# A change to a kernel

A Trainium2 kernel in raw Bass. Each change is traced through the code before it is run; then its result is given, and at the end why.

## The inputs

From the reference program:

~~~python
D_MODEL = 1024
BATCH = 1
SEQ = 1024
DEPTH = 1
MIX_DIM = D_MODEL
RWKV_HEADS = 8
RWKV_HEAD_DIM = 64
RWKV_DIM = RWKV_HEADS * RWKV_HEAD_DIM
LORA_W = 64
LORA_A = 64
LORA_G = 128
DIFF_HEADS = 4
DIFF_HEAD_DIM = 64
DIFF_DIM = DIFF_HEADS * 2 * DIFF_HEAD_DIM
RWKV_COLS = 3 * RWKV_DIM + LORA_W + LORA_A + LORA_G
DIFF_COLS = 3 * DIFF_DIM
IN_COLS = RWKV_COLS + DIFF_COLS
Q_BLOCK = 128
D_FF = 2816
CONV_WIDTH = 3
DECAY_SCALE = math.exp(-0.5)
RWKV_LN_EPS = 64e-5
NORM_EPS = 1e-6
SUBLN_EPS = 1e-5
NEG_INF = -1e30
CHUNK = 64
HEAD_DIM = 64
H_FOX = 8
H_CHK = 8
W_FOX = H_FOX * HEAD_DIM
W_CHK = H_CHK * HEAD_DIM
LEFT_CHUNKS = 8
MAX_REL = 128
N_REL = 2 * MAX_REL + 1
N_BRANCH = 2
D_FF_2 = 4 * D_MODEL
EPS = 1e-6
NEG = -1e30
N_IN = 3 * W_FOX + H_FOX + 3 * W_CHK + N_BRANCH * D_MODEL
SPLITS = tuple(np.cumsum([W_FOX, W_FOX, W_FOX, H_FOX, W_CHK, W_CHK, W_CHK]).tolist())
_drawn_inputs = setup_inputs
def setup_inputs(seed=0):
    out = dict(first_inputs(seed))
    for name, value in second_inputs(seed + 1).items():
        if name != "x":
            out[name + "_2"] = value
    return out
def setup_inputs(seed=0):
    import zlib
    import numpy as np
    out = dict(_drawn_inputs(seed))
    spreads = {}
    factors = {'k_k': 8.0,
     'ln_x_b': 5.452,
     'lambda_q1': 8.0,
     'conv_b': 3.24,
     'norm1_2': 8.0,
     'rel_bias_2': 3.632,
     'norm2_2': 4.076,
     'final_norm_2': 2.673}
    for name, (base, spread) in spreads.items():
        noise = np.random.default_rng([zlib.crc32(name.encode()), seed]).standard_normal(out[name].shape)
        drawn = base * np.exp(spread * noise) if base else spread * noise
        out[name] = __import__('jax').numpy.asarray(drawn.astype(out[name].dtype))
    for name, factor in factors.items():
        out[name] = (out[name] * factor).astype(out[name].dtype)
    return out
~~~

## The kernel

This version passes the check below. Parts that the changes do not touch are left out, as marked.

~~~python
import math
from contextlib import ExitStack
import numpy as np
import concourse.bass as bass
from concourse import mybir
F32 = mybir.dt.float32
F32R = mybir.dt.float32r
ALU = mybir.AluOpType
ACT = mybir.ActivationFunctionType
AX_X = mybir.AxisListType.X
P = 128
T = 1024
D = 1024
KT = D // P
TT = T // P
HALF = 512
# ... lines 17 to 21 left out
FF_TILES = D_FF // P
FF2_TILES = 4096 // P
IN_TILES = 26
# ... lines 25 to 61 left out
DOWN1 = FF_TILES // 2
# ... lines 63 to 66 left out
        self.sem, self.names, self.at = sem, names, 0
# ... lines 68 to 71 left out
    def done(self, instruction, name):
        assert self.names[self.at % len(self.names)] == name, (name, self.names[self.at % len(self.names)])
        self.at += 1
        instruction.then_inc(self.sem, 1)
    def wait(self, eng, name, j):
        eng.wait_ge(self.sem, j * len(self.names) + (len(self.names) + self.index[name] + 1))
# ... lines 78 to 82 left out
def build_program(nc, a, out):
    ctx = ExitStack()
    with ctx:
        base = 16512
        KB = 1024
        def at(name, offset_kb, shape, dt=F32):
            return nc.alloc_sbuf_tensor_at(name, shape, dt, offset=base + int(offset_kb * KB))
# ... lines 90 to 93 left out
        xh = at("xh", 0, [P, KT, T], F32R)
        xl = at("xl", 32, [P, KT, T], F32R)
# ... lines 96 to 101 left out
        spread_odd = at("spread_odd", 207, [P, P])
        ones = at("ones", 207.5, [P, 32])
        headones = at("headones", 206.25, [P, P])
# ... lines 105 to 110 stand in the diff
        y = at("y", 112, [P, KT, T])
        xin = at("xin", 112, [P, TT, D])
        shifted = at("shifted", 148, [P, T + 8])
# ... lines 114 to 125 left out
        dh_last = at("dh_last", 0, [P, 2, D], F32R)
        dl_last = at("dl_last", 8, [P, 2, D], F32R)
# ... lines 128 to 144 left out
        def bank2(slot):
            return ps[:, 2 * slot:2 * slot + 2, :]
        residual = dram("residual", (KT, P, T))
# ... lines 148 to 208 left out
        osb1 = [at("osb1_0", 156.25, [P, TT, P]), at("osb1_1", 200, [P, TT, P])]
        pbuf1 = at("pbuf1", 161.25, [P, 3, 2, T])
        ost1 = at("ost1", 128, [P, 2, HALF], F32R)
        ost1_lo = at("ost1_lo", 140, [P, 2, HALF], F32R)
        sq_out = at("sq_out", 102, [P, P])
        negmax1 = at("negmax1", 102.5, [P, TT, 2])
        rowsum1 = at("rowsum1", 102.625, [P, TT, 2])
        weight1 = at("weight1", 102.75, [P, TT])
        osq1 = at("osq1", 102.875, [P, TT])
        hs1 = at("hs1", 165, [P, 2, T], F32R)
        ls1 = at("ls1", 173, [P, 2, T], F32R)
        hs = at("hs", 120, [P, 2, T], F32R)
        ls = at("ls", 128, [P, 2, T], F32R)
        qs2 = at("qs2", 88, [P, 2, T], F32R)
# ... lines 223 to 244 left out
        src_ready = sem("src_ready")
        src_stored = [sem(f"src_stored{s}") for s in range(2)]
        x_hi = sem("x_hi")
        x_sq = sem("x_sq")
        x_lo = sem("x_lo")
# ... lines 250 to 259 left out
        evac_done = sem("evac_done")
# ... lines 261 to 265 left out
        def col(name, i, n=1):
            return cols[:, COL[name] + i:COL[name] + i + n]
# ... lines 268 to 284 left out
        def unit_products(pe, n, s, ready=None, first=False, x=None, before=None):
            hi, lo = x or (xh, xl)
            pe.wait_ge(w_lo, n + 1)
            if not first:
                pe.wait_ge(evac_done, n - 1)
            for kt in range(KT):
                if before is not None:
                    before(kt)
                if ready is not None:
                    pe.wait_ge(x_lo, ready + kt + 1)
# ... lines 295 to 303 left out
        def square_act(act, q, tile):
            if q >= 2:
                act.wait_ge(ss_done, q - 1)
            nc.scalar.activation(sq[:, q % 2, :], tile, ACT.Square).then_inc(x_sq, 1)
# ... lines 308 to 315 left out
        def square_sum_pe(pe, q):
            if q and q % KT == 0:
                pe.wait_ge(stat_root, q // KT)
            pe.wait_ge(x_sq, q + 1)
            quarter_sums(sq[:, q % 2, :], q % KT == 0, q % KT == KT - 1).then_inc(ss_done, 1)
        def post_sums_pe(pe, q):
# ... lines 322 to 324 left out
            pe.wait_ge(x_sq, q + KT)
            quarter_sums(sq[:, 1, :], False, True).then_inc(ss_done, 1)
        spread = bank2(3)
        def spread_pe(pe, k):
            pe.wait_ge(rstd_ready, k + 1)
            for w, half in ((spread_even, 0), (spread_odd, 1)):
                for r in range(2):
                    mm = nc.tensor.matmul(ps[:, 6 + r, half * T // 4:(half + 1) * T // 4], w[ROWS[r], :], root[ROWS[r], :],
# ... lines 333 to 337 left out
        def square_sum_dve(dve, q):
            dve.wait_ge(x_sq, q + 1)
            if q % KT == 0:
                if q:
                    dve.wait_ge(stat_root, q // KT)
                nc.vector.tensor_copy(ss[:, :], sq[:, q % 2, :]).then_inc(ss_done, 1)
            else:
# ... lines 345 to 358 stand in the diff
                square_sum_dve(dve, q)
        def apart(eng):
            eng.sem_inc(marks, 1)
        def stat_root_act(act, k):
            act.wait_ge(ss_done, KT * (k + 1))
            nc.scalar.activation(root[:, :], ps[:, STAT_BANK, 0:T // 4], ACT.Sqrt, bias=small[:, 0:1], scale=1.0 / D)\
                .then_inc(stat_root, 1)
        def stat_reciprocal(dve, k):
            dve.wait_ge(stat_root, k + 1)
            nc.vector.reciprocal(root[:, :], root[:, :]).then_inc(rstd_ready, 1)
        def paced_units(pe, n, s, r0, q0, k):
            def products(u, kt):
                t = (s + u) % 2
                return three_products(2 * t, wh[:, t, kt, :], wl[:, t, kt, :], xh[:, kt, :], xl[:, kt, :],
                                      kt == 0, kt == KT - 1)
            for kt in range(KT):
                square_sum_pe(pe, q0 + kt)
                if kt == 0:
                    pe.wait_ge(w_lo, n + 1)
                    pe.wait_ge(evac_done, n - 1)
                pe.wait_ge(x_lo, r0 + kt + 1)
                mm = products(0, kt)
                if kt == 3:
                    pe.wait_ge(w_lo, n + 2)
                    pe.wait_ge(evac_done, n)
# ... lines 384 to 431 left out
        out_act = Steps(sem("out_act"), ["square", "root", "ln0", "ln1", "hi"])
        out_dve = Steps(sem("out_dve"), ["sum", "mean", "center", "var", "rr", "norm", "gate0", "gate1"])
        out_pool = Steps(sem("out_pool"), ["lo"])
# ... lines 435 to 443 left out
        def prepare_pe(pe, j, what):
            mm = nc.tensor.matmul
            if what == "lora0" or what == "lora1":
# ... lines 447 to 457 left out
                elif h == 1:
# ... lines 459 to 467 left out
        def scores_of_block(pe, j, b):
            if b == 0:
# ... lines 470 to 477 stand in the diff
                    t = slice(b * P + r * CHUNK, b * P + (r + 1) * CHUNK)
                    ins = tile64(ps[ROWS[r], 4 * hh + 2 * g, i * P:(i + 1) * P], bt[ROWS[hh], t],
# ... lines 480 to 784 left out
        def ln_act(act, j):
            for h in range(2):
                out_pe.wait(act, f"tY{h}", j)
                out_act.done(fn_act(y_mix[:, h * HALF:(h + 1) * HALF], ps[:, out_bank(j) + 4 * h, :], ACT.Identity,
                                    bias=col("ln_x_b", j), scale=col("ln_x_w", j)), f"ln{h}")
# ... lines 790 to 849 left out
        def prepare_dve(dve, j, what):
            tt, stt = nc.vector.tensor_tensor, nc.vector.scalar_tensor_tensor
            done = pre_dve.done
            k = rkv_of(j, 1)
            if what == "sum":
                pre_act.wait(dve, "w1", j)
                pre_act.wait(dve, "Pi", j - 1)
                pre_sum.done(nc.vector.tensor_tensor_scan(css[:, :], chunk_mask[:, :], sg[:, :], 0.0, ALU.mult, ALU.add), "css")
                pre_sum.wait(dve, "css", j)
                pre_sum.done(tt(sg[:, :], css[:, :], sg[:, :], ALU.subtract), "cp")
            elif what == "clamp":
                pre_root.wait(dve, "r1", j)
                done(nc.vector.tensor_scalar(kb[:, :], kb[:, :], 1e-12, None, ALU.max), "clamp")
                pre_dve.wait(dve, "clamp", j)
            elif what[:2] == "rc":
                part = kb[:, int(what[2]) * (T // 4):(int(what[2]) + 1) * (T // 4)]
                done(nc.vector.reciprocal(part, part), what)
            elif what == "keys":
                pre_dve.wait(dve, "rc3", j)
                pre_norm.wait(dve, "n1", j)
                done(stt(out=kk[:, :], in0=k, scalar=col("k_k", j), in1=kb[:, :], op0=ALU.mult, op1=ALU.mult), "kk")
                pre_dve.wait(dve, "kk", j)
                pre_act.wait(dve, "a1", j)
                done(tt(kb[:, :], kk[:, :], iclr[:, :], ALU.mult), "kb")
            elif what == "mixed":
                pre_dve.wait(dve, "kb", j)
                done(nc.vector.tensor_scalar(iclr[:, :], iclr[:, :], 1.0, col("k_a", j), ALU.subtract, ALU.mult), "ka")
                pre_dve.wait(dve, "ka", j)
                done(stt(out=k, in0=iclr[:, :], scalar=1.0, in1=k, op0=ALU.add, op1=ALU.mult), "km")
            elif what == "decayed":
                pre_act.wait(dve, "Pp", j)
                rw_pe.wait(dve, "SK1", j - 1)
                rw_dve.wait(dve, "G1", j - 1)
                done(stt(out=ar[:, :, 0, :], in0=blocks(kk[:, :]), scalar=-1.0, in1=blocks(sg[:, :]), op0=ALU.mult,
                         op1=ALU.mult), "A")
                done(tt(ar[:, :, 1, :], blocks(rkv_of(j, 0)), blocks(dec[:, :]), ALU.mult), "R")
                pre_pool.wait(dve, "Kh", j - 1)
                done(tt(bt[:, :], kb[:, :], dec_inv[:, :], ALU.mult), "Bt")
            else:
                pre_dve.wait(dve, "km", j)
                done(tt(ktl[:, :], k, dec_inv[:, :], ALU.mult), "Kt")
                rw_pool.wait(dve, "pcI", j - 1)
                done(nc.vector.tensor_copy(pc[:, 0:T // CHUNK], dec[:, CHUNK - 1:T:CHUNK]), "pc")
        def scores_dve(dve, j):
            tt = nc.vector.tensor_tensor
# ... lines 895 to 928 left out
        def gate_dve(dve, j):
            for h in range(2):
                out_pe.wait(dve, f"gate{h}", j)
                out_act.wait(dve, f"ln{h}", j)
                part = slice(h * HALF, (h + 1) * HALF)
                out_dve.done(nc.vector.tensor_tensor(y_mix[:, part], ps[:, out_bank(j) + 4 * h, :], y_mix[:, part], ALU.mult),
                             f"gate{h}")
        def center_dve(dve, j):
            tt = nc.vector.tensor_tensor
# ... lines 938 to 957 left out
        def rwkv_dve(dve, j):
            tt = nc.vector.tensor_tensor
# ... lines 960 to 1013 left out
        def key_ends_pool(pool, j):
            tt = nc.gpsimd.tensor_tensor
# ... lines 1016 to 1021 left out
        def prepare_pool(pool, j):
            tt = nc.gpsimd.tensor_tensor
# ... lines 1024 to 1033 left out
        def rwkv_pool(pool, j):
            tt = nc.gpsimd.tensor_tensor
# ... lines 1036 to 1084 left out
        def d1_names():
            pe, act, dve = ["tv00", "s00", "tv01", "s01"], ["vt00", "vt01", "ex000", "ex001"], ["sl0", "mx000", "mx001"]
            for b in range(HEADS1 + 1):
                if b < HEADS1:
                    act.append(f"sc{b}0")
                    dve += [f"rl{b}0", f"w{b}0"]
                if b:
                    dve.append(f"os{b - 1}7")
# ... lines 1093 to 1099 stand in the diff
                dve += [f"mx{b}1{m}" for m in range(2)] + [f"pb{b}0"]
                for n in range(TT):
                    more = n + 2 < TT
                    if more:
# ... lines 1104 to 1110 stand in the diff
                        dve += [f"mx{b}{n + 2}{m}" for m in range(2)]
                    pe += [f"t{b}{n}{g}" for g in groups1(n)]
                    act.append(f"pt{b}{n}0")
# ... lines 1114 to 1119 left out
                        dve.append(f"os{b}{n - 1}")
                    if n in (2, 3) and b:
                        dve.append(f"lo{b - 1}{n - 2}")
# ... lines 1123 to 1128 stand in the diff
                        act.append(f"sq{b}{n - 1}")
                    if n == TT - 1 and b + 1 < HEADS1:
                        pe += [f"tv{b + 1}0", f"s{b + 1}0", f"tv{b + 1}1"]
# ... lines 1132 to 1137 left out
        d1_pe, d1_act, d1_dve = (Steps(sem(name), names)
                                 for name, names in zip(("d1_pe", "d1_act", "d1_dve"), d1_names()))
# ... lines 1140 to 1152 left out
        def stage1_free(eng, u):
            if u == 0:
                eng.wait_ge(src_stored[1], 16 * 4)
# ... lines 1156 to 1159 left out
        def d1_program_pe(pe):
# ... lines 1161 to 1163 left out
            def fill(count):
                for _ in range(count):
# ... lines 1166 to 1168 left out
                    kt, part, h = k // 6, k % 6 // 2, k % 2
                    if k == 0:
                        pe.wait_ge(w_lo, n + 1)
                        pe.wait_ge(evac_done, n if u < 12 else n - 1)
# ... lines 1173 to 1179 left out
            def bank_free(use):
                for steps, name in turned[0]:
                    steps.wait(pe, name, 0)
                turned[0] = use
            def scores(b, n):
                if n == 0:
                    pe.wait_ge(d1_loaded, 160 * (b + 1))
                if n:
                    d1_dve.wait(pe, f"mx{b}{n - 1}1", 0)
                elif b:
                    d1_dve.wait(pe, f"mx{b - 1}{TT - 1}1", 0)
# ... lines 1191 to 1200 left out
            def turn_values(b, h):
                bank_free([(d1_act, f"vt{b}{h}")])
# ... lines 1203 to 1206 left out
            def turn(b, n, g):
                d1_dve.wait(pe, f"pb{b}{n}", 0)
                bank_free([(d1_dve if g else d1_act, f"pt{b}{n}{g}")])
                for k in range(4 * g, min(4 * g + 4, n + 1)):
                    ins = nc.tensor.transpose(ps[:, 4, (k - 4 * g) * P:(k - 4 * g + 1) * P],
# ... lines 1212 to 1218 stand in the diff
                d1_pe.done(ins, f"to{b}{h}")
            def output(b, n):
                d1_act.wait(pe, f"pt{b}{n}0", 0)
                if n >= 4:
                    d1_dve.wait(pe, f"pt{b}{n}1", 0)
                d1_act.wait(pe, f"vt{b}1", 0)
                if n:
                    d1_dve.wait(pe, f"os{b}{n - 1}", 0)
                elif b:
                    d1_dve.wait(pe, f"os{b - 1}{TT - 1}", 0)
# ... lines 1229 to 1235 left out
            pe.wait_ge(evac_done, FIRST1)
# ... lines 1237 to 1265 left out
            d1_dve.wait(pe, f"os{b}{TT - 1}", 0)
# ... lines 1267 to 1273 left out
        def d1_program_act(act):
            fn = nc.scalar.activation
            def values(b):
                for h in range(2):
# ... lines 1278 to 1280 left out
                    d1_act.done(fn(vt1[b % 2][:, 4 * h:4 * h + 4, :], ps[:, 4, :], ACT.Copy), f"vt{b}{h}")
            def exps(b, n):
                size = (n + 1) * P
                for m in range(2):
                    d1_dve.wait(act, f"mx{b}{n}{m}", 0)
                    part = pbuf1[:, (TT * b + n) % 3, m, 0:size]
                    d1_act.done(fn(part, part, ACT.Exp, scale=-1.0, bias=negmax1[:, n, m:m + 1],
                                   accum_out=rowsum1[:, n, m:m + 1]), f"ex{b}{n}{m}")
            def scale(b, n):
                part = pbuf1[:, (TT * b + n) % 3, 0, 0:(n + 1) * P]
                d1_dve.wait(act, f"rl{b}{n}", 0)
                d1_act.done(fn(part, part, ACT.Copy, scale=rowsum1[:, n, 0:1]), f"sc{b}{n}")
            def square(b, n):
                d1_dve.wait(act, f"os{b}{n}", 0)
                if n or b:
                    d1_act.wait(act, f"sq{b}{n - 1}" if n else f"sq{b - 1}{TT - 1}", 0)
                d1_act.done(fn(sq_out[:, :], osb1[b % 2][:, n, :], ACT.Square, accum_out=osq1[:, n:n + 1]), f"sq{b}{n}")
            def root(b):
                d1_act.wait(act, f"sq{b}{TT - 1}", 0)
                d1_act.done(fn(osq1[:, :], osq1[:, :], ACT.Sqrt, bias=small[:, 3:4], scale=1.0 / P), f"root{b}")
            def output(b, h):
                d1_pe.wait(act, f"to{b}{h}", 0)
                act.wait_ge(parked1_stored, 32 * b)
                d1_act.done(fn(ost1[:, h, :], ps[:, 4, :], ACT.Copy, scale=small[:, 4:5]), f"ot{b}{h}")
            def store(b):
                d1_act.wait(act, f"ot{b}1", 0)
                act.dma_start(parked1[b, 0], ost1[:, :, :].bitcast(F32).rearrange("p h n -> p (h n)"))\
                    .then_inc(parked1_stored, 16)
                d1_dve.wait(act, f"lo{b}1", 0)
# ... lines 1310 to 1313 left out
            for b in range(HEADS1):
                scale(b, 0)
# ... lines 1316 to 1360 left out
        def d1_program_dve(dve):
            tt, stt = nc.vector.tensor_tensor, nc.vector.scalar_tensor_tensor
            shifts = []
            def slope(b):
                if b:
                    d1_dve.wait(dve, f"mx{b - 1}{TT - 1}1", 0)
# ... lines 1367 to 1369 left out
            def maxima(b, n):
# ... lines 1371 to 1373 left out
                if step >= 3:
                    ob, on = divmod(step - 3, TT)
                    d1_pe.wait(dve, f"t{ob}{on}{on // 4}", 0)
                d1_dve.wait(dve, f"sl{b}", 0)
# ... lines 1378 to 1382 left out
            def inverse(b, n):
                d1_act.wait(dve, f"ex{b}{n}1", 0)
                d1_dve.done(nc.vector.reciprocal(rowsum1[:, n, :], rowsum1[:, n, :]), f"rl{b}{n}")
                d1_dve.wait(dve, f"rl{b}{n}", 0)
                d1_dve.done(tt(weight1[:, n:n + 1], rowsum1[:, n, 1:2], small[:, 2:3], ALU.mult), f"w{b}{n}")
            def combine(b, n):
                d1_act.wait(dve, f"sc{b}{n}", 0)
                d1_dve.wait(dve, f"w{b}{n}", 0)
                p = pbuf1[:, (TT * b + n) % 3, :, 0:(n + 1) * P]
                d1_dve.done(stt(out=p[:, 0, :], in0=p[:, 1, :], scalar=weight1[:, n:n + 1], in1=p[:, 0, :],
                                op0=ALU.mult, op1=ALU.add), f"pb{b}{n}")
            def output(b, n):
                d1_pe.wait(dve, f"o{b}{n}", 0)
                d1_dve.done(nc.vector.tensor_copy(osb1[b % 2][:, n, :], ps[:, 5, n % 4 * P:n % 4 * P + P]), f"os{b}{n}")
            def normed(b):
# ... lines 1398 to 1406 stand in the diff
                                in1=ost1[:, h, :].bitcast(F32), op0=ALU.mult, op1=ALU.subtract), f"lo{b}{h}")
            def evac(u):
# ... lines 1409 to 1411 left out
                elif u == 12:
                    d1_pe.wait(dve, f"o{HEADS1 - 1}{TT - 1}", 0)
                elif u:
                    dve.wait_ge(stage_ready, u)
                nc.vector.tensor_tensor(shifted_of(u), bank2(fill_slot(u)), rstd[:, :], ALU.mult)\
                    .then_inc(evac_done, 1)
# ... lines 1418 to 1420 left out
            def shift(count=None):
                for u in shifts[:count]:
                    tile = ORDER1[FIRST1 + u]
                    dve.wait_ge(evac_done, FIRST1 + u + 1)
# ... lines 1425 to 1437 left out
                    stt(out=stage1[:, u % 2, :], in0=diff_t[:, :], scalar=col("mu_shift", tile),
# ... lines 1439 to 1445 left out
            for b in range(HEADS1):
                inverse(b, 0)
                if b:
                    output(b - 1, TT - 1)
# ... lines 1450 to 1457 stand in the diff
                        maxima(b, n + 2)
                    if n >= 4:
# ... lines 1460 to 1462 left out
                        d1_dve.done(nc.vector.tensor_copy(pt1[:, n % 2, HALF:HALF + size], ps[:, 4, 0:size]), f"pt{b}{n}1")
                    if n:
                        output(b, n - 1)
                    if n in (2, 3) and b:
# ... lines 1467 to 1472 stand in the diff
                    if n == TT - 1 and b + 1 < HEADS1:
                        slope(b + 1)
# ... lines 1475 to 1478 left out
            normed(b)
# ... lines 1480 to 1483 left out
            for what in ("clamp", "rc0", "rc1", "rc2", "rc3", "sum"):
                prepare_dve(dve, 0, what)
# ... lines 1486 to 1493 stand in the diff
        def d1_loads(sp, b):
            if b:
# ... lines 1496 to 1659 left out
        def a2_program_pe(pe):
# ... lines 1661 to 1663 left out
            def fill(count):
                for _ in range(count):
# ... lines 1666 to 1668 left out
                    kt, part, h = k // 6, k % 6 // 2, k % 2
# ... lines 1670 to 1722 left out
            def outputs(b, pair):
# ... lines 1724 to 1731 left out
                for kb in range(old[0], new[-1] + 1):
                    lo = 0 if kb in old else P
                    hi = 2 * P if kb in new else P
# ... lines 1735 to 1771 left out
        def a2_program_act(act):
            fn = nc.scalar.activation
# ... lines 1774 to 1779 left out
            def exps(b, n):
                size = P * len(keys_of(b, n))
                for m in range(2):
                    a2_dve.wait(act, f"mx{b}{n}{m}", 0)
                    part = pbuf[:, (TT * b + n) % 3, m, 0:size]
                    a2_act.done(fn(part, part, ACT.Exp, scale=-1.0, bias=negmax2[:, n, m:m + 1],
                                   accum_out=rowsum2[:, n, m:m + 1]), f"ex{b}{n}{m}")
# ... lines 1787 to 1794 left out
            def store(b, h):
                part = slice(h * HALF, (h + 1) * HALF)
# ... lines 1797 to 1839 left out
        def a2_program_dve(dve):
            def maxima(b, n):
# ... lines 1842 to 1844 left out
                if step >= 3:
                    ob, on = divmod(step - 3, TT)
# ... lines 1847 to 1866 left out
            def low(b, h):
                a2_act.wait(dve, f"ot{b}{h}", 0)
                if b < PAIRS - 1:
                    dve.wait_ge(parked_stored[h], 32 * b)
                    lo, hi = ost_lo[:, h, :], ost[:, h, :]
                else:
                    part = slice(h * HALF, (h + 1) * HALF)
                    lo, hi = xl[:, b, part], xh[:, b, part]
# ... lines 1875 to 1887 left out
            for b in range(PAIRS):
                maxima(b, 1)
                for n in range(TT):
# ... lines 1891 to 1894 left out
                    for m in range(2):
                        part = pbuf[:, (TT * b + n) % 3, m, 0:size]
# ... lines 1897 to 1971 left out
        down_added = sem("down_added")
# ... lines 1973 to 2001 left out
        def post_add(dve, k, kt, gain, r0, q0):
# ... lines 2003 to 2005 left out
            dve.wait_ge(x_lo, r0 + kt - 1)
            dve.wait_ge(x_sq, q0 + kt - 1)
            dve.wait_ge(src_stored[s], 16 * ((r0 + kt) // 2))
# ... lines 2009 to 2018 left out
        def post_norm_act(act, k, r0, q0, pre_gain):
            for kt in range(KT):
                prep_act(act, r0 + kt, q0 + kt, pre_gain, (added, KT * k + kt + 1))
                act.dma_start(residual[kt], src[:, kt % 2, :]).then_inc(src_stored[kt % 2], 16)
        def post_norm_loads(sp, k):
            for s in range(2):
                sp.wait_ge(src_stored[s], 16 * 4 * (k + 1))
            for kt in range(KT):
                if kt >= 2:
                    sp.wait_ge(added, KT * k + kt - 1)
                sp.dma_start(hres[:, kt % 2, :], residual[kt]).then_inc(h_loaded[kt % 2], 16)
# ... lines 2030 to 2041 left out
        def split_last_hi(act, d, units):
            act.wait_ge(d_loaded, 16 * d + 16)
            act.wait_ge(mm_done, units)
            nc.scalar.activation(dh_last[:, :, :], draw[:, :, :], ACT.Copy).then_inc(d_hi, 1)
        def split_last_lo(pool, d):
# ... lines 2047 to 2070 stand in the diff
                                        lo[:, kt, :], kt == 0, kt == 1)
                mm.then_inc(down_done, 1)
        def turn_residual(pe, kt):
# ... lines 2074 to 2077 left out
            elif kt == 1:
# ... lines 2079 to 2090 left out
        def last_down_add(dve, d):
            dve.wait_ge(gain_loaded, 16)
            for m in range(TT + 1):
                if m < TT:
                    dve.wait_ge(down_done, KT * d + m + 2)
                    nc.vector.tensor_tensor(y[:, m, :], bank2(2 + m % 2), y[:, m, :], ALU.add).then_inc(down_added, 1)
                if m:
                    t = m - 1
                    dve.wait_ge(out_root, m)
                    nc.vector.reciprocal(token_rstd[:, t:t + 1], token_ss[:, t:t + 1]).then_inc(out_rstd, 1)
# ... lines 2101 to 2104 left out
        def token_roots_act(act, d):
            for m in range(TT):
                act.wait_ge(down_added, KT * d + m + 2)
# ... lines 2108 to 2110 left out
                nc.scalar.activation(token_ss[:, m:m + 1], token_ss[:, m:m + 1], ACT.Sqrt, bias=small[:, 0:1],
                                     scale=1.0 / D).then_inc(out_root, 1)
        def add_one(dve, d, m):
            dve.wait_ge(down_done, KT * d + m + 2)
            nc.vector.tensor_tensor(y[:, m, :], bank2(2 + m % 2), y[:, m, :], ALU.add).then_inc(down_added, 1)
# ... lines 2116 to 2121 left out
        def y_squares_act(act, d, q0):
            for m in range(KT):
                act.wait_ge(down_added, KT * d + m + 2)
                square_act(act, q0 + m, y[:, m, :])
        ff1_act = Steps(sem("ff1_act"), [f"{x}{t}" for t in range(2) for x in ("cg", "cv", "ge", "h")])
        ff1_dve = Steps(sem("ff1_dve"), [f"{x}{t}" for t in range(2) for x in ("ag", "bg", "av", "bv", "m", "l")])
        ff2_act = Steps(sem("ff2_act"), [f"h{t}" for t in range(2)])
        ff2_dve = Steps(sem("ff2_dve"), [f"{x}{t}" for t in range(2) for x in ("r", "l")])
        def ff1_dve_chunk(dve, c, par, d=None, last=None):
# ... lines 2131 to 2173 left out
        def ff1_act_chunk(act, c, par, last=False, begun=False):
            for t in range(2):
                if t and not last:
                    split_down_hi(act, c)
                for r, x in enumerate("gv"):
# ... lines 2179 to 2189 left out
                    ff1_act.done(nc.scalar.activation(cb[:, r, :], ub[:, r, 2:T + 2], ACT.Identity,
                                                      scale=col_at("conv_w", 2 * 2 * FF_TILES + tile),
                                                      bias=col_at("conv_b", tile)), f"c{x}{t}")
# ... lines 2193 to 2200 left out
        def ff2_dve_chunk(dve, c, par, d=None, last=None):
# ... lines 2202 to 2225 left out
        def ff2_act_chunk(act, c, par, last=False, first=False):
            for t in range(2):
# ... lines 2228 to 2234 left out
                ff2_dve.wait(act, f"r{t}", c)
                act.wait_ge(down_done, KT * (DOWN1 - 1 + c) + 1)
# ... lines 2237 to 2243 left out
        def _(sp):
# ... lines 2245 to 2267 left out
            def lora_weights(j):
                pre_pe.wait(sp, "i1", j - 1)
                sp.dma_start(lora_w[0:64, :], a["w_decay_up"][:, j * P:(j + 1) * P]).then_inc(lora_w_ready, 16)
                sp.dma_start(lora_w[64:128, :], a["w_iclr_up"][:, j * P:(j + 1) * P]).then_inc(lora_w_ready, 16)
# ... lines 2272 to 2278 left out
                out_pe.wait(sp, "gate1", j - 1)
                sp.dma_start(gate_w[:, :], a["w_gate_up"][:, j * P:(j + 1) * P]).then_inc(gate_w_ready, 16)
# ... lines 2281 to 2291 stand in the diff
            gate_weights(RWKV_TILES - 1)
            d1_reload(sp)
# ... lines 2294 to 2299 left out
            with sp.Fori(0, DOWN1 - 1) as c:
# ... lines 2301 to 2304 left out
            c = DOWN1 - 1
# ... lines 2306 to 2310 left out
            sp.wait_ge(down_done, KT * DOWN1 + 1)
            post_norm_loads(sp, 1)
            sp.wait_ge(x_lo, 17)
            sp.dma_start(small[0:FOX_HEADS, 5:6], a["forget_bias"]).then_inc(fa_loaded, 16)
# ... lines 2315 to 2376 left out
            gain = a["final_gain"]
# ... lines 2378 to 2390 left out
        def _(pool):
# ... lines 2392 to 2454 left out
            pool.wait_ge(x_lo, 16)
# ... lines 2456 to 2466 left out
            pool.wait_ge(x_lo, 24)
# ... lines 2468 to 2495 left out
            split_last_lo(pool, DOWN1 + DOWN2 - 1)
        @block.scalar
        def _(act):
            for steps in (pre_act, pre_root, sc_act, rw_act, out_act, d1_act, a2_act, ff1_act,
                          ff2_act):
                steps.start(act)
            act.wait_ge(cols_ready, 16)
            nc.scalar.activation(small[:, 4:5], col("diff_subln", 0), ACT.Copy, scale=1.0 - LAM_INIT)\
# ... lines 2504 to 2507 left out
            for kt in range(KT):
                s = kt % 2
# ... lines 2510 to 2516 stand in the diff
                s = u % 2
                split_hi(act, u + 2, s)
                act.wait_ge(evac_done, u + 1)
# ... lines 2520 to 2533 left out
            for kt in range(KT):
# ... lines 2535 to 2538 left out
                nc.scalar.activation(y[:, kt, :], bank2(n % 2), ACT.Copy).then_inc(evac_done, 1)
                act.wait_ge(evac_done, n + 1)
# ... lines 2541 to 2563 left out
            nc.scalar.activation(fa_abs[:, :], fa_abs[:, :], ACT.Exp, scale=-1.0).then_inc(fa_act, 1)
            act.wait_ge(fa_act, 2)
            nc.scalar.activation(fa_abs[:, :], fa_abs[:, :], ACT.Ln, bias=ones[0:FOX_HEADS, 0:1]).then_inc(fa_act, 1)
# ... lines 2567 to 2569 left out
            for u in range(QKV2):
                k = u % 2
                split_hi(act, U_QKV2 + 2 + u, (U_QKV2 + k) % 2)
                act.wait_ge(evac_done, U_QKV2 + 1 + u)
# ... lines 2574 to 2606 left out
        def _(pe):
# ... lines 2608 to 2615 left out
            for kt in range(KT + 2):
                if kt < KT:
                    if kt % 4 == 0:
                        pe.wait_ge(x_loaded[kt // 4], 16 * TT // 2)
                    if kt >= 2:
                        pe.wait_ge(src_ready, kt - 1)
# ... lines 2622 to 2626 left out
                if k >= 0:
# ... lines 2628 to 2630 left out
                    pe.wait_ge(x_lo, k + 1)
                    mm = three_products(0, wh[:, 0, k, :], wl[:, 0, k, :], xh[:, k, :], xl[:, k, :], k == 0, k == KT - 1)
            mm.then_inc(mm_done, 1)
            pe.wait_ge(src_ready, KT)
# ... lines 2635 to 2652 left out
            def up_chunk(c, h):
                for k in range(4):
                    if k == 2:
                        down_products(pe, ff1_dve, c - 1, c - 1, h)
                    unit_products(pe, U_UP + 4 * c + k, k % 2)
            with pe.Fori(0, DOWN1 // 2 - 1) as i:
                for h in range(2):
                    up_chunk(2 * i + 1 + h, h)
            up_chunk(DOWN1 - 2, 0)
# ... lines 2662 to 2668 stand in the diff
            unit_products(pe, U_QKV2 + 1, U_FA % 2)
            with pe.Fori(1, QKV2 // 2) as i:
                for k in range(2):
                    unit_products(pe, U_QKV2 + 2 * i + k, (U_QKV2 + k) % 2)
            a2_program_pe(pe)
            for m in range(KT):
# ... lines 2675 to 2677 left out
                pe.wait_ge(evac_done, n - 1 if m else n)
                for kt in range(KT):
                    if m == 0 and kt < PAIRS - 1:
                        pe.wait_ge(park_loaded[kt], 32)
                    elif m == 0:
                        a2_dve.wait(pe, f"xl{PAIRS - 1}1", 0)
# ... lines 2684 to 2700 left out
            token_products(pe, ff2_dve, 0, DOWN1, 0)
            unit_products(pe, U_UP2 + 3, (U_UP2 + 3) % 2)
            def chunk(c, h):
                for k in range(2):
                    if k:
                        token_products(pe, ff2_dve, c - 1, DOWN1 - 1 + c, h)
# ... lines 2707 to 2709 left out
                for h in range(2):
                    chunk(2 * i + 1 + h, h)
            c = DOWN2 - 1
# ... lines 2713 to 2719 stand in the diff
                          ff2_dve):
                steps.start(dve)
            dve.sem_inc(down_added, 1)
# ... lines 2723 to 2740 left out
            nc.vector.tensor_copy(small[:, 2:3], ps[:, 4, 0:1]).then_inc(lam_dve, 1)
            dve.wait_ge(cols_ready, 16)
            for kt in range(KT + 1):
# ... lines 2744 to 2758 stand in the diff
                stage1_free(dve, u)
                if u < 4:
                    nc.vector.scalar_tensor_tensor(out=stage1[:, k, :], in0=bank2(k), scalar=0.125, in1=rstd[:, :],
                                                   op0=ALU.mult, op1=ALU.mult).then_inc(evac_done, 1)
                else:
                    nc.vector.tensor_tensor(stage1[:, k, :], bank2(k), rstd[:, :], ALU.mult).then_inc(evac_done, 1)
# ... lines 2765 to 2773 left out
            for s in range(2):
                dve.wait_ge(src_stored[s], 16 * 8)
# ... lines 2776 to 2791 left out
            for s in range(2):
                dve.wait_ge(src_stored[s], 16 * 12)
            nc.vector.tensor_tensor(fa[:, :], ps[0:FOX_HEADS, 0:2, :].rearrange("p a n -> p (a n)"),
                                    rstd[0:FOX_HEADS, :], ALU.mult).then_inc(evac_done, 1)
            dve.wait_ge(fa_loaded, 16)
            dve.wait_ge(evac_done, U_FA + 1)
            nc.vector.tensor_scalar(fa[:, :], fa[:, :], small[0:FOX_HEADS, 5:6], None, ALU.add).then_inc(fa_dve, 1)
# ... lines 2799 to 2807 left out
            for u in range(QKV2):
# ... lines 2809 to 2811 left out
                if u % 12 < 4:
                    nc.vector.scalar_tensor_tensor(out=stage[:, k, :], in0=bank2(n % 2), scalar=0.125, in1=rstd[:, :],
                                                   op0=ALU.mult, op1=ALU.mult).then_inc(evac_done, 1)
                else:
                    nc.vector.tensor_tensor(stage[:, k, :], bank2(n % 2), rstd[:, :], ALU.mult)\
                        .then_inc(evac_done, 1)
# ... lines 2818 to 2882 left out
~~~

## The check

Each version is built for the chip and then run in the instruction-level simulator with its race detector on. The run must end, and the outputs must be finite and agree with the reference within bounds. A version can fail by a data race, a semaphore race, a deadlock, NaN or inf, wrong values, a read of memory that it has not written, or a refusal by the build. The simulator fills memory that was never written with NaN and refuses most reads of bytes that still belong to an earlier tile.

## Change 1, to the kernel above

~~~diff
--- before.py
+++ after.py
@@ -105,6 +105,7 @@
         small = at("small", 206.75, [P, 64])
         rstd = at("rstd", 144, [P, T])
         src = at("src", 184, [P, 2, T])
+        src_first = [src[:, 0, :], src[:, 1, :], at("src2", 157, [P, T])[:, :], at("src3", 161, [P, T])[:, :]]
         sq = at("sq", 192, [P, 2, T])
         ss = at("ss", 200, [P, T])
         root = at("root", 200, [P, T // 4])
@@ -345,14 +346,14 @@
                 dve.wait_ge(ss_done, q)
                 nc.vector.tensor_tensor(ss[:, :], ss[:, :], sq[:, q % 2, :], ALU.add).then_inc(ss_done, 1)
         def prep_act(act, r, q, gain, ready):
-            kt, s = r % KT, r % 2
+            kt, tile = r % KT, src_first[r % 4] if r < KT else src[:, r % 2, :]
             act.wait_ge(ready[0], ready[1])
-            nc.scalar.activation(xh[:, kt, :], src[:, s, :], ACT.Identity, scale=col(gain, kt)).then_inc(x_hi, 1)
-            square_act(act, q, src[:, s, :])
+            nc.scalar.activation(xh[:, kt, :], tile, ACT.Identity, scale=col(gain, kt)).then_inc(x_hi, 1)
+            square_act(act, q, tile)
         def prep_dve(dve, r, q, gain, sums=False):
-            kt, s = r % KT, r % 2
+            kt, tile = r % KT, src_first[r % 4] if r < KT else src[:, r % 2, :]
             dve.wait_ge(x_hi, r + 1)
-            nc.vector.scalar_tensor_tensor(out=xl[:, kt, :], in0=src[:, s, :], scalar=col(gain, kt),
+            nc.vector.scalar_tensor_tensor(out=xl[:, kt, :], in0=tile, scalar=col(gain, kt),
                                            in1=xh[:, kt, :].bitcast(F32), op0=ALU.mult, op1=ALU.subtract)\
                 .then_inc(x_lo, 1)
             if sums:
@@ -470,8 +471,8 @@
                 pre_dve.wait(pe, "Bt", j)
                 if j:
                     rw_dve.wait(pe, "G1", j - 1)
-                else:
-                    pe.wait_ge(evac_done, IN_TILES)
+            elif b == 4 and j == 0:
+                pe.wait_ge(evac_done, IN_TILES)
             g, i = b // 4, b % 4
             for hh in range(2):
                 for r in range(2):
@@ -1093,7 +1094,7 @@
                     act.append(f"sq{b - 1}7")
                 if b == HEADS1:
                     act += [f"root{b - 1}", f"ot{b - 1}0", f"ot{b - 1}1"]
-                    dve += [f"rr{b - 1}"] + [f"on{b - 1}{i}" for i in range(TT)] + [f"lo{b - 1}0", f"lo{b - 1}1"]
+                    dve += [f"rr{b - 1}", f"on{b - 1}", f"lo{b - 1}0", f"lo{b - 1}1"]
                     pe += [f"to{b - 1}0", f"to{b - 1}1"]
                     break
                 act += [f"ex{b}1{m}" for m in range(2)]
@@ -1104,7 +1105,6 @@
                         pe.append(f"s{b}{n + 2}")
                     if n == 1 and b:
                         act.append(f"root{b - 1}")
-                        dve += [f"rr{b - 1}"] + [f"on{b - 1}{i}" for i in range(TT)]
                     if n + 1 < TT:
                         dve += [f"rl{b}{n + 1}", f"w{b}{n + 1}"]
                     if more:
@@ -1123,6 +1123,8 @@
                     if n + 1 < TT:
                         act.append(f"sc{b}{n + 1}")
                         dve.append(f"pb{b}{n + 1}")
+                    if n == 1 and b:
+                        dve += [f"rr{b - 1}", f"on{b - 1}"]
                     if more:
                         act += [f"ex{b}{n + 2}{m}" for m in range(2)]
                     if n:
@@ -1212,7 +1214,7 @@
                                               pbuf1[:, (TT * b + n) % 3, 0, k * P:(k + 1) * P], ident[:, :])
                 d1_pe.done(ins, f"t{b}{n}{g}")
             def turn_output(b, h):
-                d1_dve.wait(pe, f"on{b}{TT - 1}", 0)
+                d1_dve.wait(pe, f"on{b}", 0)
                 bank_free([(d1_act, f"ot{b}{h}"), (d1_dve, f"lo{b}{h}")])
                 for i in range(4):
                     ins = nc.tensor.transpose(ps[:, 4, i * P:(i + 1) * P], osb1[b % 2][:, 4 * h + i, :], ident[:, :])
@@ -1398,9 +1400,8 @@
                 d1_act.wait(dve, f"root{b}", 0)
                 d1_dve.done(nc.vector.reciprocal(osq1[:, :], osq1[:, :]), f"rr{b}")
                 d1_dve.wait(dve, f"rr{b}", 0)
-                for i in range(TT):
-                    part = osb1[b % 2][:, i, :]
-                    d1_dve.done(nc.vector.tensor_scalar(part, part, osq1[:, i:i + 1], None, ALU.mult), f"on{b}{i}")
+                part = osb1[b % 2][:, :, :]
+                d1_dve.done(tt(part, part, osq1[:, :].unsqueeze(2).broadcast_to([P, TT, P]), ALU.mult), f"on{b}")
             def low(b, h):
                 d1_act.wait(dve, f"ot{b}{h}", 0)
                 d1_dve.done(stt(out=ost1_lo[:, h, :], in0=ps[:, 4, :], scalar=small[:, 4:5],
@@ -1450,8 +1451,6 @@
                 maxima(b, 1)
                 combine(b, 0)
                 for n in range(TT):
-                    if n == 1 and b:
-                        normed(b - 1)
                     if n + 1 < TT:
                         inverse(b, n + 1)
                     if n + 2 < TT:
@@ -1467,6 +1466,8 @@
                         low(b - 1, n - 2)
                     if n + 1 < TT:
                         combine(b, n + 1)
+                    if n == 1 and b:
+                        normed(b - 1)
                     shift()
                     for u in ENDS1.get((b, n), ()):
                         evac(u)
@@ -1486,8 +1487,8 @@
             evac(12)
             prepare_dve(dve, 0, "keys")
             prepare_dve(dve, 0, "mixed")
+            prepare_dve(dve, 0, "decayed")
             evac(13)
-            prepare_dve(dve, 0, "decayed")
             scores_dve(dve, 0)
             strict_scores_dve(dve, 0)
             shift()
@@ -2047,24 +2048,27 @@
             pool.wait_ge(d_hi, d + 1)
             nc.gpsimd.tensor_tensor(dl_last[:, :, :], draw[:, :, :], dh_last[:, :, :].bitcast(F32), ALU.subtract)\
                 .then_inc(d_lo, 1)
-        def down_products(pe, steps, c, d, par, hi=None, lo=None):
+        def down_bank_free(pe, d, m, behind):
+            if m > 1:
+                pe.wait_ge(down_added, KT * d + m)
+            else:
+                pe.wait_ge(down_added, KT * d + (m if behind else 1))
+        def down_products(pe, steps, c, d, par, hi=None, lo=None, behind=False):
             hi, lo = hi or dh, lo or dl
             pe.wait_ge(d_lo, d + 2)
             steps.wait(pe, "l1", c)
             for m in range(KT):
-                if m != 1:
-                    pe.wait_ge(down_added, KT * d + max(m - 1, 0) + 1)
+                down_bank_free(pe, d, m, behind)
                 for kt in range(2):
                     mm = three_products(4 + 2 * (m % 2), hi[:, kt, m * P:(m + 1) * P], lo[:, kt, m * P:(m + 1) * P],
                                         fh[:, par, kt, :], fl[:, par, kt, :], kt == 0, kt == 1)
                 mm.then_inc(down_done, 1)
-        def token_products(pe, steps, c, d, par, hi=None, lo=None):
+        def token_products(pe, steps, c, d, par, hi=None, lo=None, behind=False):
             hi, lo = hi or dh, lo or dl
             pe.wait_ge(d_lo, d + 2)
             steps.wait(pe, "l1", c)
             for m in range(TT):
-                if m != 1:
-                    pe.wait_ge(down_added, KT * d + max(m - 1, 0) + 1)
+                down_bank_free(pe, d, m, behind)
                 t = slice(m * P, (m + 1) * P)
                 for kt in range(2):
                     mm = three_products(4 + 2 * (m % 2), fh[:, par, kt, t], fl[:, par, kt, t], hi[:, kt, :],
@@ -2281,11 +2285,13 @@
             lora_weights(0)
             gate_weights(0)
             d1_program_sp(sp)
+            lora_weights(1)
             for s in range(2):
                 sp.wait_ge(stage_stored[s], STAGES1)
             sp.wait_ge(mm_done, IN_TILES)
             for j in range(1, RWKV_TILES):
-                lora_weights(j)
+                if j >= 2:
+                    lora_weights(j)
                 rwkv_loads(j)
                 if j >= 2:
                     gate_weights(j - 1)
@@ -2510,7 +2516,9 @@
                 if kt == 4:
                     split_hi(act, 1, 1, first=True)
                 prep_act(act, kt, kt, "ln_attn_pre", (src_ready, kt + 1))
-                act.dma_start(residual[kt], src[:, s, :]).then_inc(src_stored[s], 16)
+                if kt >= 2:
+                    act.wait_ge(src_stored[s], 16 * (kt // 2))
+                act.dma_start(residual[kt], src_first[kt % 4]).then_inc(src_stored[s], 16)
             stat_root_act(act, 0)
             rstd_copy_act(act, 0)
             for u in range(FIRST1):
@@ -2662,7 +2670,7 @@
             for k in range(4):
                 unit_products(pe, U_UP + 4 * (DOWN1 - 1) + k, k % 2)
             down_products(pe, ff1_dve, DOWN1 - 2, DOWN1 - 2, 1)
-            down_products(pe, ff1_dve, DOWN1 - 1, DOWN1 - 1, 0, dh_last, dl_last)
+            down_products(pe, ff1_dve, DOWN1 - 1, DOWN1 - 1, 0, dh_last, dl_last, behind=True)
             post_sums_pe(pe, 24)
             spread_pe(pe, 3)
             paced_units(pe, U_FA, 0, 16, 32, 4)
@@ -2713,7 +2721,7 @@
             for k in range(2):
                 unit_products(pe, U_UP2 + 2 * c + k, (U_UP2 + k) % 2)
             token_products(pe, ff2_dve, c - 1, DOWN1 - 1 + c, (c - 1) % 2)
-            token_products(pe, ff2_dve, c, DOWN1 + c, c % 2, dh_last, dl_last)
+            token_products(pe, ff2_dve, c, DOWN1 + c, c % 2, dh_last, dl_last, behind=True)
         @block.vector
         def _(dve):
             for steps in (pre_dve, pre_sum, sc_dve, rw_dve, out_dve, d1_dve, a2_dve, ff1_dve,
@@ -2744,15 +2752,17 @@
                 s = kt % 2
                 if kt < KT:
                     dve.wait_ge(xt_done, kt + 1)
-                    if kt >= 2:
-                        dve.wait_ge(x_lo, kt - 1)
-                        dve.wait_ge(x_sq, kt - 1)
-                        dve.wait_ge(src_stored[s], 16 * (kt // 2))
-                    nc.vector.tensor_copy(src[:, s, :], bank2(1 + 2 * s)).then_inc(src_ready, 1)
+                    if kt >= 4:
+                        dve.wait_ge(x_lo, kt - 3)
+                        dve.wait_ge(x_sq, kt - 3)
+                        dve.wait_ge(src_stored[s], 16 * (kt // 2 - 1))
+                    nc.vector.tensor_copy(src_first[kt % 4], bank2(1 + 2 * s)).then_inc(src_ready, 1)
                 if kt:
                     prep_dve(dve, kt - 1, kt - 1, "ln_attn_pre")
             stat_reciprocal(dve, 0)
             dve.wait_ge(rstd_copied, 1)
+            for s in range(2):
+                dve.wait_ge(src_stored[s], 16 * 4)
             for u in range(FIRST1):
                 k = u % 2
                 dve.wait_ge(mm_done, u + 1)
~~~

### Trace

1. Hunks in order.
- `src_first`: two new 4 KiB tiles, `src2` at 157-161 KB and `src3` at 161-165 KB.
- `prep_act`/`prep_dve`: read `src_first[r % 4]` for r < 8.
- `scores_of_block`: the `evac_done >= IN_TILES` wait moves from b=0 to b=4 (j=0).
- `d1_names`: eight `on` steps become one, and `rr`, `on` move later in iteration n=1.
- `turn_output`: waits on the new name.
- `normed(b)`: one broadcast `tt` over `osb1`, scaled by `osq1`.
- DVE attention loop: `normed(b - 1)` moves after `combine`.
- DVE tail: `decayed` goes before `evac(13)`.
- `down_bank_free`: new `behind` form of the `down_added` wait.
- SP: `lora_weights(1)` is issued earlier.
- ACT/DVE first pass: `src_stored`, `x_lo`, `x_sq` thresholds for four slots.

2. Four source slots. DVE writes slot kt%4. For kt=4 it waits `x_lo >= 1`, `x_sq >= 1`, `src_stored[0] >= 16`, which cover the low split, the square and the store of kt=0. For kt=7 it waits `x_lo >= 4`, `x_sq >= 4`, `src_stored[1] >= 32`, which cover kt=3 (its store is the second on s=1). The `x_hi` reader of the old tile was waited by DVE in `prep_dve`. Every slot reuse is covered.

3. Could two DMAs now share one `src_stored` semaphore in flight? The Trainium skill's DMA page warns that early engine completions of a later DMA fill the count. ACT now waits `src_stored[s] >= 16 * (kt // 2)` before each store from kt=2: kt=2 waits 16, kt=6 waits 48. Only one store per semaphore is in flight, so the thresholds are exact.

4. PSUM in that pass: `bank2(1 + 2 * s)` is still two slots, and PE still waits `src_ready >= kt - 1`, so the copy of kt-2 precedes the transpose of kt. That closes. The new bytes 157-165 KB overlap `osb1_0` (156.25-160.25) and `pbuf1` (161.25-185.25), and end where `hs1` begins at 165. The added DVE waits `src_stored[s] >= 64` before the u loop order later DVE writes after the stores. Whether a left-out buffer lives there during the first pass cannot be read from the printed lines.

5. Scores before the last evacuation. Blocks 0-3 have g=0 and write banks 0 and 4; blocks 4-7 write banks 2 and 6. With IN_TILES=26 and fill units up to u=13, FIRST1 is 12. PE waits `evac_done, n if u < 12 else n - 1`, so u=12 (n=24) may start before u=11 is evacuated and must use another slot than u=11. The slot table is left out. `evac(12)` stands before `keys` and `decayed` on DVE, and PE waits `Bt`, so slot 12 is free. The remaining unit 13 would be guarded at b=4 if it sits in banks 6-7, the slot left by u=11. Nothing printed contradicts that.

6. Does `decayed` ahead of `evac(13)` create a cycle? `evac(13)` needs PE's fill, issued before the scores; `decayed` needs `Pp` and prior steps, and formerly it ran before the last `shift()`, so it does not need tile 13 shifted. No cycle appears.

7. `down_bank_free`. With behind false, m=0 waits 8d+1 and m≥2 waits 8d+m, as before; m=1 gets 8d+1, already met. With behind true, m=0 waits 8d. The counter starts at 1 through `sem_inc(down_added, 1)`, so 8d means adds 0-6 of product d-1 are done; m=6 was the last user of slot 2. m=1 waits 8d+1, meaning add 7 is done and slot 3 is free. m=2 waits 8d+2, the add of m=0. These counts are right.

8. `lora_weights(1)` waits `i1` of j=0, so `lora_w` is released by its PE reader; the loop skips j=1, so the number of increments is unchanged. No double load.

9. Broadcast `tt`: in0 and out are [P, 8, 128], in1 is `osq1` [P, 8] with a zero last step. All are in SBUF fp32 and it reads as an ordinary three-dim pattern. `d1_dve.wait(dve, f"rr{b}", 0)` covers the same-engine read after write of `osq1`.

10. Order of names against the program at n=1: the program does `inverse(2)`, `maxima(3)`, `output(b,0)`, `combine(b,2)`, `normed(b-1)`. Names: `rl2 w2`, `mx3*`, `os{b}0`, `pb{b}2`, `rr{b-1}`, `on{b-1}`. The assert in `done` holds. `low(b-1,0)` at n=2 follows `on`, and PE's `turn_output` waits `on{b-1}`; PE's `to` transposes therefore remain ordered.

11. What else did the old position of `normed` protect? `osq1` is single-buffered: ACT writes columns by `accum_out=osq1[:, n:n + 1]` in `square(b, n)`, takes the root in place, then DVE inverts it in place and reads it in `on`. Who holds back `square(b, 0)`, which writes column 0 for the next head, until `on{b-1}` has read column 0? Its waits are `d1_dve.wait(act, f"os{b}{n}", 0)` and, for n=0 and b>0, `sq{b-1}7`. Nothing else is in that function.

12. Before the change, DVE at n=1 did `rr{b-1}`, `on{b-1}0..7`, then later `os{b}0`. The `os{b}0` count thus included all reads of `osq1`, and `square(b,0)` was ordered. After the change `os{b}0` comes before `rr{b-1}` and `on{b-1}`, so the same wait is satisfied with both still to run.

13. Does another ACT wait in iteration n=1 of head b=1 close it? ACT names give `root0`, `pt110`, `sc12`, `ex130`, `ex131`, `sq10`. `sc12` waits `rl12`; `ex131` waits `mx131`; both precede `os10` on DVE. `pt110` follows PE's `t110`, which waits `pb11`, done in iteration n=0. `ot00`, which would follow `on0` through PE's `to00`, is not before `sq10`: PE can only make `to00` after `on0`, and its `lo00` partner comes at n=2. The middle of the ACT program is left out, but a direct wait on the old `on07` name would no longer resolve, and the diff renames only the one in `turn_output`.

14. The consequence for b=1: ACT's `sq10` accumulates into `osq1[:, 0:1]` while DVE's `rr0` reads and rewrites `osq1[:, :]` and `on0` reads it. Nothing orders these. If ACT lands first, head 0's token tile 0 is scaled from head 1's sum of squares; if it lands during or before `rr0`, the new sum is also inverted and spoils head 1. The other columns: `sq11` waits `os11` at n=2 on DVE, which is after `on0`, so only column 0 is exposed.

15. Weighing: the slot rotation, the down-product counts and the early scores hold as far as printed. An exposed access is `square(b,0)` against `normed(b-1)` on `osq1` column 0, cross-engine and on every head after the first. It is unordered on any schedule, so the race detector should report it before values are compared; wrong values are the alternative only if it escapes detection.

Verdict before the run: it fails with a data race (chance of passing: 6 in 100).

### Result

The version failed with a data race.

~~~text
RaceCondition: Single-core race (core 0)
WRITE(osq1_166) without proper synchronization with prior op WRITE(osq1_166) which is DVE instruction #148, but this WRITE is only synchronized with DVE instructions through #146.
Prior Instruction I-18345 : DVE Reciprocal wait:S[d1_act]>=234 out=[dt.float32@osq1_166_set:[[8, 128], [1, 8]]] in=[dt.float32@osq1_166_set:[[8, 128], [1, 8]]]  update:S[d1_dve]++1
Current Instruction I-1754 : ACT Activation wait:S[d1_act]>=227 out=[dt.float32@sq_out_162_set:[[128, 128], [1, 128]], dt.float32@osq1_166_set:[[8, 128], [1, 1]]] in=[dt.float32@osb1_1_158_set:[[1024, 128], [1, 128]], 0, 1, 0] func=ActivationFunctionType.Square  update:S[d1_act]++1
~~~

## Trying a fix

Steps 11 to 14 found this fault. DVE #148 is `rr0`, waiting `root0` at 234; ACT's `sq10` waits `sq07` at 227 and is synchronized only through #146, `os10`. The repair tried here orders `square(b, 0)` after `on{b-1}`, which reads `osq1` last.

~~~diff
--- before.py
+++ after.py
@@ -1295,4 +1295,6 @@
             def square(b, n):
                 d1_dve.wait(act, f"os{b}{n}", 0)
+                if b and n == 0:
+                    d1_dve.wait(act, f"on{b - 1}", 0)
                 if n or b:
                     d1_act.wait(act, f"sq{b}{n - 1}" if n else f"sq{b - 1}{TT - 1}", 0)
~~~

The wait orders the column 0 write after both `rr` and `on` of the previous head; later columns already follow through `os{b}1`. No cycle should arise: DVE needs only `sc{b}2` and `root{b-1}` from ACT there, and both precede `sq{b}0` in the name list. No step count or space changes. The remaining risk is a hidden fault in the early scores, whose fill slots are left out, or in the later parts of the change. Chance of passing: 85 in 100.

The patched version passed the check.

The pass confirms that the added wait cures the race under the simulator's detector; the patched version was not run on a chip. ACT gives up overlapping `square(b, 0)` with the previous head's `rr` and `on`. No hunk was tested alone. The forecast's two ACT steps are those that `combine(b, 2)` and `normed(b - 1)` wait for; earlier in iteration n=1 `inverse(b, 2)` waits `ex{b}21`, which precedes `sq{b}0` in the name list too.

## Why change 1 failed

The deciding rule is in the code: of DVE's own work, a count covers only what DVE issued up to it. In the passing kernel `normed(b - 1)` opened iteration n=1, ahead of `os{b}0`, so the wait on that step also covered every access to `osq1`. The Trainium skill's architecture page calls engines independent and unsynchronised access a real hazard, so a chip is exposed to wrong scales (not run).

The trace in hindsight. Steps 11 to 13 decided it, by asking what the old place of `normed` protected and finding `os10` now signalled before `rr0`. The message confirms the pair of step 14 for `rr0`; the overlap with `on0` is in the code but not in the message. Step 4 left open other buffers at 157-165 KB, step 5 inferred `FIRST1` and guessed at the fill slots, and step 13 lacked the middle of the ACT program. The message settles the last for `sq10` against `rr0`. The patched version keeps the four source tiles, the early scores, the `behind` counts and the broadcast multiply, and its pass settles those together, for the simulator only.

To carry over. When a block is moved later on an engine's queue past a step that other engines wait for, list the buffers the block reads or writes and check whether another engine's later write to them, or read of what the block writes, relied on that step's count.
